# A change to a kernel

A Trainium2 kernel in raw Bass. Each change is traced through the code before it is run; then its result is given, and at the end why.

## The inputs

From the reference program:

~~~python
D_MODEL = 1024
BATCH = 1
SEQ = 256
DEPTH = 2
GRID_W = 64
CTX_LEN = 256
NORM_EPS = 1e-6
ROPE_BASE = 10000.0
Q_BLOCK = 128
MLA_HEADS = 6
MLA_Q_RANK = 256
MLA_KV_RANK = 128
MLA_NOPE = 64
MLA_ROPE = 32
MLA_V = 64
MLA_WIDTH = MLA_HEADS * MLA_V
MLA_SCALE = (MLA_NOPE + MLA_ROPE) ** -0.5
SWA_HEADS = 6
SWA_KV_HEADS = 2
SWA_REP = SWA_HEADS // SWA_KV_HEADS
SWA_HEAD_DIM = 64
SWA_WINDOW = 128
SWA_WIDTH = SWA_HEADS * SWA_HEAD_DIM
SWA_SCALE = SWA_HEAD_DIM ** -0.5
CONV_CH = 256
CONV_K = 3
MIX_WIDTH = MLA_WIDTH + SWA_WIDTH + CONV_CH
IN_SPLITS = (MLA_Q_RANK, MLA_KV_RANK, MLA_ROPE, SWA_WIDTH, SWA_KV_HEADS * SWA_HEAD_DIM, SWA_KV_HEADS * SWA_HEAD_DIM, CONV_CH, CONV_CH, CONV_CH)
IN_WIDTH = sum(IN_SPLITS)
N_EXPERTS = 16
EXPERT_FF = 512
EC_CAPACITY_FACTOR = 2
N_MOD = 6
HEAD_DIM = 64
N_HEADS = 4
MIX_WIDTH_2 = N_HEADS * HEAD_DIM
N_BRANCH = 4
MASK_VALUE = -1e30
SB_QBLOCK = 128
RWKV_DECAY_LORA = 64
RWKV_AAA_LORA = 64
RWKV_MV_LORA = 32
RWKV_GATE_LORA = 128
def setup_inputs(seed=0):
    out = dict(first_inputs(seed))
    for name, value in second_inputs(seed + 1).items():
        if name != "x":
            out[name + "_2"] = value
    return out
def setup_inputs(seed=0):
    import zlib
    import numpy as np
    out = dict(_drawn_inputs(seed))
    spreads = {}
    factors = {'norm1_g': 2.764,
     'mla_q_norm_g': 8.0,
     'mla_kv_norm_g': 8.0,
     'swa_sink': 64.0,
     'norm2_g': 3.036,
     'rwkv_k_k_2': 6.447,
     'rwkv_gn_w_2': 6.118,
     'rwkv_gn_b_2': 6.445,
     'rwkv_v0_2': 5.288,
     'hgrn_gn_g_2': 6.519,
     'norm2_g_2': 2.851,
     'final_g_2': 8.002}
    for name, (base, spread) in spreads.items():
        noise = np.random.default_rng([zlib.crc32(name.encode()), seed]).standard_normal(out[name].shape)
        drawn = base * np.exp(spread * noise) if base else spread * noise
        out[name] = jnp.asarray(drawn.astype(out[name].dtype))
    for name, factor in factors.items():
        out[name] = (out[name] * factor).astype(out[name].dtype)
    return out
~~~

## The kernel

This version passes the check below. Parts that the changes do not touch are left out, as marked.

~~~python
import numpy as np
import concourse.bass as bass
from concourse import mybir
from contextlib import ExitStack
from itertools import chain, islice
F32 = mybir.dt.float32
U32 = mybir.dt.uint32
ALU = mybir.AluOpType
ACT = mybir.ActivationFunctionType
AX = mybir.AxisListType.X
P = 128
D = 1024
KD = D // P
S = 256
# ... lines 15 to 17 left out
L = 2
H1 = 6
NE, CAP, FF = 16, 32, 512
DFF = 2816
NF = DFF // P
# ... lines 23 to 25 left out
SLOT = 4096
RING = 3
LEVELS = 7
ROWS_AT_ONCE = 12
def constants():
    cols, at, width = ([], []), {}, [0, 0]
    def put(name, a, first=False):
# ... lines 33 to 36 left out
        at[name] = (first, width[first], a.shape[1])
# ... lines 38 to 47 left out
    for l in range(LEVELS):
        n = 2 ** l
        a, b = i[:, None] // n, i[None, :] // n
        lev.append((a // 2 == b // 2) & (a % 2 == 0) & (b % 2 == 1))
# ... lines 52 to 107 left out
class Book:
    def __init__(self):
        self.old, self.new = {}, {}
    def turn(self):
        self.old, self.new = self.new, {}
FAMILY = {w: family for family, words in {
# ... lines 114 to 116 left out
    "decays": ("bonus", "rk", "moved", "decayed", "exponents", "exponentials"), "turned": ("streams", "sinks", "cond"), "normed": ("unit", "raw"),
# ... lines 118 to 121 left out
class Signals:
    def __init__(self, engine, nc, ctx, book):
        self.engine, self.nc, self.ctx, self.book, self.sems, self.n = engine, nc, ctx, book, {}, {}
        self.last = None
    def sem(self, kind):
        kind = family(kind)
        if kind not in self.sems:
            self.sems[kind] = self.ctx.enter_context(self.nc.semaphore(f"{self.engine}_{kind}"))
            self.n[kind] = 0
        return self.sems[kind]
    def mark(self, *key):
        s, kind = self.sem(key[0]), family(key[0])
        self.n[kind] += 1
        self.book.new[(self.engine,) + key] = self.n[kind]
        self.last = (kind, self.n[kind])
        return s, 1
    def at(self, *key):
        return self.sem(key[0]), self.book.old.get((self.engine,) + key, 1)
    def now(self, kind):
        return self.sem(kind), self.n[family(kind)]
    def close(self, tag):
        self.book.new[("join", self.engine, tag)] = self.last
    def closed(self, tag):
        kind, n = self.book.old.get(("join", self.engine, tag)) or ("chain", 0)
        return (self.sem(kind), n) if n else None
def program(nc, A, out, book):
    ctx = ExitStack()
    with ctx:
        def sb(name, n):
            return ctx.enter_context(nc.sbuf_tensor(name, [P, n], F32))
        def sem(name):
# ... lines 153 to 159 stand in the diff
        V, SC, PE = nc.vector, nc.scalar, nc.tensor
        ring = sb("ring", RING * SLOT)
        x = sb("x", KD * T2)[:, :].rearrange("p (k t) -> p k t", k=KD)
        h = sb("h", KD * T2)[:, :].rearrange("p (k t) -> p k t", k=KD)
        cst = sb("cst", N_BOTH)
        vec = sb("vec", 256)
        mods = sb("mods", 2 * 96)[:, :].rearrange("p (l m s) -> p l m s", l=L, s=2)
        stat = sb("stat", 160)
        rstd = sb("rstd", T2)
        wa2 = sb("wa2", L * 256)[:, :].rearrange("p (l n) -> p l n", l=L)
# ... lines 170 to 175 left out
        AR = max(AR1 + n_first, 25096)
        arena = sb("arena", AR)
        o = AR1
        cst1 = arena[:, o:o + N_FIRST]
        o += N_FIRST
        uq = arena[:, o:o + L * 1152].rearrange("p (l k n) -> p l k n", l=L, k=2)
        o += L * 1152
        ukv = arena[:, o:o + L * 768].rearrange("p (l n) -> p l n", l=L)
        o += L * 768
        rtr = arena[:, AR - L * 128:AR].rearrange("p (l k e) -> p l k e", l=L, k=KD)
        sinkb = arena[:, o:o + L * 12].rearrange("p (l n) -> p l n", l=L)
        o += L * 12
        COND_AT, COND_N = 2 * ROWS_AT_ONCE - 2, 2 * ROWS_AT_ONCE + 30
        cond32 = arena[:, o:o + COND_N * KD].rearrange("p (k n) -> p k n", k=KD)
        cond_rows = [arena[:, AR1 - 1024:AR1 - 512], arena[:, AR1 - 512:AR1]]
        assert o + COND_N * KD <= AR - L * 128
        banks = [ctx.enter_context(nc.psum_tensor(f"bank{i}", [P, 512], F32)) for i in range(8)]
        def C(name):
            first, a, n = CONST_AT[name]
            return (cst1 if first else cst)[:, a:a + n]
# ... lines 196 to 203 left out
        def tiles(off, n, w):
            return arena[:, off:off + n * w].rearrange("p (n w) -> p n w", n=n)
        def flat(a):
            return a.rearrange("p c t -> p (c t)")
        def mm(o, lhsT, rhs, k, n):
            return PE.matmul(o, lhsT, rhs, start=(k == 0), stop=(k == n - 1))
        turn, rotating = [0], [7]
        holder = [None] * 8
        def got(*key):
            return (scalar if ("scalar",) + key in book.old else vector).at(*key)
        def take(pe, *key):
            if key[0] == "hgrn_scores":
                b = 6 + key[-1]
            elif key[0] == "mods_rows":
                b = 7
            elif key[0] == "tokens":
                b = 4 + 2 * key[1] + key[2]
            elif key == ("mean", "final2"):
                b = 3
            else:
                b = turn[0] % rotating[0]
                turn[0] += 1
            if holder[b]:
                pe.wait_ge(*got(*holder[b]))
                if holder[b][0] == "expert_down":
                    pe.wait_ge(*vector.at(*holder[b]))
            holder[b] = key
            book.new[("bank",) + key] = b
            return banks[b]
        def keep_busy(pe, n):
            b = take(pe, "idle", turn[0])
            for _ in range(2 * n):
                mm(b[:, 0:2 * P], ones, cst[:, 0:2 * P], 0, 1)
            holder[(turn[0] - 1) % rotating[0]] = None
        def bank(*key):
            return banks[book.old.get(("bank",) + key, 0)]
        def join(me, eng, tag):
            me.close(tag)
            for s in (tensor, scalar, vector):
                value = s.closed(tag)
# ... lines 244 to 252 stand in the diff
            home.append(best)
            holder_before.append(holds[best])
            fills.append(sum(a == best for a in home))
            holds[best] = n
        def w_chunk(src, k, n):
            stream.append((src.rearrange("(k p) n -> p k n", p=P), k, n))
            settle([*range(RING)] + [CONST_SLOT] * first_block[0])
        def expert_homes(l, e):
            return [*range(RING), CONST_SLOT, *(FREED if l == L - 1 and e else ())]
        def run_chunk(l, e, src, k, n):
            stream.append((src.rearrange("(p k) n -> p k n", p=P), k, n))
            settle(expert_homes(l, e))
# ... lines 265 to 270 left out
        def ada_slot(l, i):
            return ADA_AT[l].index(i) + l * ADA_CUT[1] if i in ADA_AT[l] else None
# ... lines 273 to 276 left out
        def ada_chunk(l, i):
            w_chunk(A["ada_w"][l, :, i * 512:(i + 1) * 512], KD, 512)
        last_expert, ffn_at, first_block[0] = [], [], True
        for i in range(ADA_FIRST):
            ada_chunk(0, i)
        for l in range(L):
            for c, (a, b) in enumerate(IN1):
                w_chunk(A["w_in"][l, :, a:b], KD, b - a)
# ... lines 285 to 288 left out
            for i in range(2):
                w_chunk(A["w_o"][l, :, i * 512:(i + 1) * 512], KD, 512)
            for e in range(NE):
                run_chunk(l, e, A["exp_w_gate"][l, e], KD, FF)
                run_chunk(l, e, A["exp_w_up"][l, e], KD, FF)
                stream.append((A["exp_w_down"][l, e].rearrange("(h p b) n -> p h b n", h=2, b=2), FF // P, D))
                settle(expert_homes(l, e) if e else [STORE_SLOT])
            last_expert.append(len(stream) - 1)
        first_block[0] = False
        for l in range(L):
            for a, b in IN2:
                w_chunk(A["w_in_2"][l, :, a:b], KD, b - a)
            for i in range(2):
                for br in range(4):
                    a = 3584 + br * D + i * 512
                    w_chunk(A["w_in_2"][l, :, a:a + 512], KD, 512)
            for i in range(2):
                w_chunk(A["w_branch_2"][l].rearrange("b k n -> (b k) n")[:, i * 512:(i + 1) * 512], 8, 512)
            for i in range(2):
                w_chunk(A["w_out_2"][l, :, i * 512:(i + 1) * 512], KD, 512)
            ffn_at.append(len(stream))
            for i in range(6):
                n = min(512, DFF - i * 512)
# ... lines 312 to 328 stand in the diff
        def next_weights(pe):
            n = at[0]
            at[0] += 1
            pe.wait_ge(loaded[home[n]], 16 * fills[n])
            return slot(n)
        def chunk_read():
            book.new[("used", at[0] - 1)] = tensor.last
        eps, warmed = stat[:, 100:101], stat[:, 102:103]
        stage = arena[:, 12288:12672].rearrange("p (s c) -> p s c", c=P)
        xtok = arena[:, 8192:8192 + 4096].rearrange("p (s j d) -> p s j d", s=2, j=2)
# ... lines 339 to 391 left out
        def start_scalar(act):
# ... lines 393 to 395 left out
            for k in range(KD):
                act.wait_ge(*tensor.at("streams", 1, k))
                SC.activation(x[:, k, S:T2], bank("streams", 1, k)[:, 0:S], ACT.Copy).then_inc(*scalar.mark("streams", 1, k))
# ... lines 399 to 409 left out
        def rows_tensor(pe, l, i):
            first, n = ada_group(l, i)
            w, r = next_weights(pe), i - first
            if r == 0:
                take(pe, "mods_rows", l, first)
# ... lines 415 to 419 left out
            chunk_read()
        def rows_scalar(act, l, i):
            first, n = ada_group(l, i)
            if i < first + n - 1:
                return
            if first:
                act.wait_ge(*tensor.at("mods", l, 0))
            act.wait_ge(*tensor.at("mods_rows", l, i))
            SC.activation(cond_rows[l], banks[7][:, :], ACT.Copy).then_inc(*scalar.mark("mods_rows", l, first))
        def ada_tensor(pe, l, i):
            first, n = ada_group(l, i)
            if i < first + n - 1:
                return
            pe.wait_ge(*scalar.at("mods_rows", l, first))
# ... lines 434 to 436 left out
            last.then_inc(*tensor.mark("mods", l, first))
        def ada_vector(dve, l, i):
            first, n = ada_group(l, i)
            if i < first + n - 1:
                return
            dve.wait_ge(*tensor.at("mods", l, first))
# ... lines 443 to 445 left out
            for s in range(2):
                V.tensor_tensor(dst[:, :, :, s], src[:, :, :, s], bias, ALU.add).then_inc(*vector.mark("mods", l, first))
# ... lines 448 to 500 left out
        def unit_vector(dve, T, tag, gain=None, dst=None, then=None, ahead=None):
# ... lines 502 to 505 left out
            for k in range(KD):
                if gain is None:
                    V.tensor_tensor(h[:, k, 0:T], x[:, k, 0:T], rstd[:, 0:T], ALU.mult).then_inc(*vector.mark("unit", tag, k))
                else:
                    V.scalar_tensor_tensor((h if dst is None else dst)[:, k, 0:T], x[:, k, 0:T], gain(k), rstd[:, 0:T], ALU.mult, ALU.mult)\
# ... lines 511 to 515 left out
        raw = h[:, :, S:T2]
        both_gain, both_square, eps2 = stat[:, 128:136], stat[:, 136:144], stat[:, 104:105]
        square_rows = arena[:, 10240:10240 + KD * P].rearrange("p (k n) -> p k n", k=KD)
# ... lines 519 to 533 left out
        def raw_vector(dve, tag, k, gain, made):
            dve.wait_ge(*made)
            V.tensor_scalar(raw[:, k, :], x[:, k, 0:S], gain(k), None, ALU.mult).then_inc(*vector.mark("raw", tag, k))
        def m_gain(tag):
            if tag == "final2":
                return lambda k: vc("final_g_2", k)
            return lambda k: vc("norm1_g_2" if tag[0] == "m1" else "norm2_g_2", 8 * tag[1] + k)
# ... lines 541 to 543 left out
        def modulation_vector(dve, l, gname, sc):
            dve.wait_ge(*vector.now("mods"))
            V.scalar_tensor_tensor(gcol, mods[:, l, sc:sc + 8, :], 1.0,
                                   vc(gname, 8 * l, 8).unsqueeze(2).broadcast_to((P, 8, 2)), ALU.add, ALU.mult)\
             .then_inc(*vector.mark("modulation", 2 * l + (sc > 8)))
            dve.wait_ge(*vector.now("modulation"))
        def project_tensor(pe, w, c0, n, T, key, parts=None, fresh=None):
# ... lines 551 to 555 left out
                last = mm(ps, w[:, k, c0:c0 + n], h[:, k, 0:T], k, KD)
            last.then_inc(*tensor.mark(*key))
        def project_raw_tensor(pe, w, c0, ps, key, tag):
            for k in range(KD):
                pe.wait_ge(*vector.at("raw", tag, k))
                last = mm(ps, w[:, k, c0:c0 + P], raw[:, k, :], k, KD)
            return last
        def out_vector(dve, dst, src, *key):
            dve.wait_ge(*tensor.at(*key))
            V.tensor_copy(dst, src).then_inc(*vector.mark(*key))
# ... lines 566 to 571 stand in the diff
        def rotate_vector(dve, q, cos, sin, K, key):
            dve.wait_ge(*tensor.at(*key))
            ps = bank(*key)[K, 0:S]
            V.tensor_tensor(ps, ps, sin, ALU.mult).then_inc(*vector.mark("chain"))
            link(dve, V.tensor_tensor(q, q, cos, ALU.mult))
            V.tensor_tensor(q, q, ps, ALU.add).then_inc(*vector.mark(*key))
        def attend_tensor(pe, heads, prob, probT, tag, between=None):
            def scores(i):
                q, keys, nk = heads[i][0:3]
                for j in range(2):
# ... lines 582 to 611 left out
        def attend_vector(dve, heads, prob, probT, tag, between=None):
            def stats(i):
                nk, mask, sink, scale = heads[i][2], heads[i][6], heads[i][7], heads[i][8]
                nx, nm, es = (stat[:, 32 + 8 * (i % 2) + 2 * n:34 + 8 * (i % 2) + 2 * n] for n in range(3))
                for j in range(2):
                    dve.wait_ge(*tensor.at("scores", tag, i, j))
                    b = bank("scores", tag, i, j)
                    if mask is not None:
# ... lines 620 to 622 left out
                nsk = sink.broadcast_to((P, 2))
                V.scalar_tensor_tensor(nm, nx, scale, nsk, ALU.mult, ALU.min).then_inc(*vector.mark("maxima", tag, i))
                dve.wait_ge(*vector.now("maxima"))
                V.tensor_tensor(es, nm, nsk, ALU.subtract).then_inc(*vector.mark("sunk", tag, i))
# ... lines 627 to 714 left out
        def hybrid_tensor(pe, l):
# ... lines 716 to 773 left out
            first, w = at[0], []
# ... lines 775 to 784 left out
                        book.new[("used", first + i)] = tensor.last
# ... lines 786 to 881 left out
        def hybrid_scalar(act, l):
# ... lines 883 to 909 left out
            for i in range(H1):
                SC.activation(k96[HI, i, :], krb[HI, 0, :], ACT.Copy).then_inc(*scalar.mark("chain"))
            join(scalar, act, ("heads", l))
            SC.activation(mix[:, 6:8, 0:TQ], cv[:, :, 0:TQ], ACT.Copy).then_inc(*scalar.mark("chain"))
# ... lines 914 to 1018 left out
        def expert_tensor(pe, l, e):
# ... lines 1020 to 1023 left out
            for which in ("expert_gate", "expert_up"):
# ... lines 1025 to 1036 left out
                last.then_inc(*tensor.mark(which, l, e))
# ... lines 1038 to 1151 left out
        def moe_vector(dve, l):
# ... lines 1153 to 1165 left out
            V.tensor_tensor(a, lg, wide_mx, ALU.subtract).then_inc(*vector.mark("logits", l))
# ... lines 1167 to 1181 left out
            for half in range(2):
                for s in range(NS):
                    for j in range(2):
                        V.tensor_tensor(sel[l][s][j][:, 8 * half:8 * half + 8, :],
                                        posT[l][:, j, s, 8 * half:8 * half + 8].unsqueeze(2).broadcast_to((P, 8, CAP)),
                                        C("slots").unsqueeze(1).broadcast_to((P, 8, CAP)), ALU.is_equal).then_inc(*vector.mark("sel", l, s, half))
# ... lines 1188 to 1235 left out
        pool0 = o
# ... lines 1237 to 1290 left out
        def stick_vector(dve, l):
# ... lines 1292 to 1297 left out
            V.tensor_tensor(E2, E2, C("stick").unsqueeze(1).broadcast_to((P, 4, 512)), ALU.mult).then_inc(*vector.mark("stick_keep", l))
# ... lines 1299 to 1409 left out
        def logits_vector(dve):
            l0, l1 = vc("hgrn_lb_logits_2", 0, 2), vc("hgrn_lb_logits_2", 2, 2)
            link(dve, V.tensor_tensor(top, l0, l1, ALU.max))
            V.tensor_tensor(e0, l0, top, ALU.subtract).then_inc(*vector.mark("chain"))
            V.tensor_tensor(e1, l1, top, ALU.subtract).then_inc(*vector.mark("hgrn_lb"))
        def hgrn_vector(dve, l):
# ... lines 1416 to 1434 left out
            for c in range(2):
                V.tensor_tensor_scan(B_h[:, c, :], ones[:, 0:1].broadcast_to((P, S)), D_h[:, c, :], 0.0, ALU.mult, ALU.add).then_inc(*vector.mark("chain"))
            dve.wait_ge(*vector.now("chain"))
            yield
            for lev in range(LEVELS + 1):
# ... lines 1440 to 1445 left out
                V.tensor_tensor(D4[:, :, :, 0:half], mid, B4[:, :, :, 0:half], ALU.subtract).then_inc(*vector.mark("chain"))
                V.tensor_tensor(D4[:, :, :, half:n], B4[:, :, :, half:n], mid, ALU.subtract).then_inc(*vector.mark("hgrn_decay", l, lev))
# ... lines 1448 to 1617 left out
        level_masked, identity_added = sem("level_masked"), sem("identity_added")
        def rwkv_pool(pool, l):
# ... lines 1620 to 1624 left out
            for lev in range(LEVELS):
                if lev:
                    pool.wait_ge(*tensor.at("NT_T", l, lev - 1, 1))
                if lev == 1:
                    pool.wait_ge(level_masked, LEVELS * l + 1)
                    for par in range(2):
                        nc.gpsimd.tensor_tensor(TT[:, par * 512:(par + 1) * 512].rearrange("p (u t) -> p u t", u=4),
                                                NL[par].rearrange("p (u t) -> p u t", u=4),
                                                ident.unsqueeze(1).broadcast_to((P, 4, P)), ALU.add).then_inc(identity_added, 1)
# ... lines 1634 to 1639 left out
        def rwkv_vector(dve, l):
# ... lines 1641 to 1681 left out
            m2 = mid.rearrange("p (c j) -> p c j", c=2)
# ... lines 1683 to 1685 left out
            V.tensor_tensor(ld, rt, ld, ALU.subtract).then_inc(*vector.mark("exponents", l))
# ... lines 1687 to 1701 left out
            for name, dst, a, bq, m in pairs(W):
                for par in range(2):
                    dve.wait_ge(*tensor.at("pairs", l, name, par))
                    V.tensor_tensor(dst[:, par * 512:(par + 1) * 512].rearrange("p (u t) -> p u t", u=4),
                                    bank("pairs", l, name, par)[:, :].rearrange("p (u t) -> p u t", u=4),
                                    C(m).unsqueeze(1).broadcast_to((P, 4, P)), ALU.mult).then_inc(*vector.mark("pairs", l, name, par))
# ... lines 1708 to 1751 left out
        def rwkv_scalar(act, l):
            W = rwkv_buffers()
            act.wait_ge(vector.sem("shifted_r"), book.old.get(("vector", "shifted_67", l), 1))
# ... lines 1755 to 1757 left out
            for dst, w_, src, sl, bias in LORA:
# ... lines 1759 to 1763 left out
                else:
                    SC.activation(W[dst], halves(b), ACT.Copy).then_inc(*scalar.mark("lora", l, dst))
# ... lines 1766 to 1935 left out
        def mixer_vector(dve, l):
            if l:
                unit_vector(dve, S, ("m1", l), m_gain(("m1", l)))
            else:
                dve.wait_ge(*scalar.at("mean", ("m1", 0)))
                link(dve, V.reciprocal(rstd[:, 0:S], rstd[:, 0:S]))
                for k in range(KD):
                    V.tensor_tensor(h[:, k, 0:S], raw[:, k, :], rstd[:, 0:S], ALU.mult).then_inc(*vector.mark("normed", ("m1", 0), k))
# ... lines 1944 to 2018 left out
        hid = arena[:, 0:NF * S].rearrange("p (f t) -> p f t", f=NF)
        def after_ffn(l):
            return ("m1", l + 1) if l < L - 1 else "final2"
        FAST = [(i, which) for i in range(1, 6) for which in range(2)]
        MOVED = P // 2 * KD
        token_sums = [arena[:, pool0 + 6144 + n * MOVED:pool0 + 6144 + (n + 1) * MOVED].rearrange("p (k t) -> p k t", k=KD // 2) for n in range(4)]
        def quarters(i):
            return min(4, NF - 4 * i) // 2
# ... lines 2027 to 2029 left out
        def weight_sums(n, i):
            c = quarters(i) * P
            o = pool0 + n % 2 * 3072
            return [arena[:, o + m * 1024:o + m * 1024 + 4 * c].rearrange("p (k n) -> p k n", k=4) for m in range(3)]
        def kept(n, i):
            o, c = pool0 + 8192 + n % 2 * 1024, quarters(i) * P
            return [arena[:, o + m * 256:o + m * 256 + c].rearrange("p (m t) -> p m t", t=P) for m in range(4)]
        def part_of(b, i):
            return b[:, 0:quarters(i) * P].rearrange("p (m t) -> p m t", t=P)
        up_sums = arena[:, pool0 + 10240:pool0 + 11264].rearrange("p (f t) -> p f t", t=S)
        def weight_sums_vector(dve, l, n):
            i, which = FAST[n]
            m = ffn_at[l] + 2 * i + which
            (b11, b12), (b21, b22) = weight_quarters(slot(m), i)
            t1, t2, t4 = weight_sums(n, i)
            dve.wait_ge(loaded[home[m]], 16 * fills[m])
            if n >= 2:
                dve.wait_ge(*tensor.at("product", l, n - 2, 4))
            V.tensor_tensor(t1, b12, b11, ALU.subtract).then_inc(*vector.mark("weights", l, n, 1))
            V.tensor_tensor(b12, b22, b12, ALU.subtract).then_inc(*vector.mark("weights", l, n, 3))
            dve.wait_ge(*vector.now("weights"))
            V.tensor_tensor(t2, b22, t1, ALU.subtract).then_inc(*vector.mark("weights", l, n, 2))
            dve.wait_ge(*vector.now("weights"))
            V.tensor_tensor(t4, b21, t2, ALU.subtract).then_inc(*vector.mark("weights", l, n, 4))
        def token_sums_vector(dve, l):
            s1, s2, s3, s4 = token_sums
            (a11, a12), (a21, a22) = [[h[:, 4 * b:4 * b + 4, a * P:(a + 1) * P] for b in range(2)] for a in range(2)]
            dve.wait_ge(*vector.now("normed"))
            V.tensor_tensor(s1, a21, a22, ALU.add).then_inc(*vector.mark("token_sums", l, 1))
            V.tensor_tensor(s3, a11, a21, ALU.subtract).then_inc(*vector.mark("token_sums", l, 3))
            dve.wait_ge(*vector.now("token_sums"))
            V.tensor_tensor(s2, s1, a11, ALU.subtract).then_inc(*vector.mark("token_sums", l, 2))
            dve.wait_ge(*vector.now("token_sums"))
            V.tensor_tensor(s4, a12, s2, ALU.subtract).then_inc(*vector.mark("token_sums", l, 4))
        def products_tensor(pe, l, n):
            i, which = FAST[n]
            (b11, b12), (b21, b22) = weight_quarters(next_weights(pe), i)
            t1, t2, t4 = weight_sums(n, i)
            t3 = b12
            s1, s2, s3, s4 = token_sums
            def product(p, w, tokens):
                b = take(pe, "product", l, n, p)
                for m in range(quarters(i)):
                    for k in range(4):
                        last = mm(b[:, m * P:(m + 1) * P], w[:, k, m * P:(m + 1) * P], tokens[:, k, :], k, 4)
                last.then_inc(*tensor.mark("product", l, n, p))
            first, second = h[:, :, 0:P], h[:, :, P:S]
            product(1, b11, first[:, 0:4])
            product(2, b21, first[:, 4:8])
            pe.wait_ge(*vector.at("token_sums", l, 4))
            pe.wait_ge(*vector.at("weights", l, n, 2))
            product(6, t2, s2)
            product(5, t1, s1)
            product(3, b22, s4)
            product(7, t3, s3)
            pe.wait_ge(*vector.at("weights", l, n, 4))
            product(4, t4, second[:, 4:8])
            chunk_read()
        def products_scalar(act, l, n):
            i, which = FAST[n]
            f, nf = 4 * i, 2 * quarters(i)
            act.wait_ge(*tensor.at("product", l, n, 1))
            if n >= 2:
                act.wait_ge(*vector.at("product", l, n - 2, 2))
            SC.activation(kept(n, i)[0], part_of(bank("product", l, n, 1), i), ACT.Copy).then_inc(*scalar.mark("product", l, n, 1))
            if which == 0:
                act.wait_ge(*vector.at("product", l, n, 4))
                SC.activation(hid[:, f:f + nf, :], hid[:, f:f + nf, :], ACT.Silu).then_inc(*scalar.mark("ffn_gate", l, f))
        def products_vector(dve, l, n):
            i, which = FAST[n]
            c, f = quarters(i), 4 * i
            p1, u2, u3, u4 = kept(n, i)
            g = hid[:, f:f + 2 * c]
            dst = up_sums[:, 0:2 * c] if which else g
            def add(o, a, p, free=True):
                dve.wait_ge(*tensor.at("product", l, n, p))
                V.tensor_tensor(o, a, part_of(bank("product", l, n, p), i), ALU.add).then_inc(*vector.mark("product" if free else "partial", l, n, p))
            dve.wait_ge(*scalar.at("product", l, n, 1))
            add(dst[:, 0:c, 0:P], p1, 2)
            add(u2, p1, 6)
            dve.wait_ge(*vector.now("product"))
            add(u4, u2, 5, free=False)
            dve.wait_ge(*vector.now("partial"))
            add(dst[:, c:2 * c, 0:P], u4, 3)
            add(u3, u2, 7)
            dve.wait_ge(*vector.now("product"))
            if which:
                dve.wait_ge(*scalar.at("ffn_gate", l, f))
                V.tensor_tensor(g[:, :, 0:P], g[:, :, 0:P], dst[:, :, 0:P], ALU.mult).then_inc(*vector.mark("ffn_up", l, f, 0))
            add(dst[:, c:2 * c, P:S], u3, 5)
            add(dst[:, 0:c, P:S], u3, 4)
            if which:
# ... lines 2122 to 2127 stand in the diff
                for which in ("ffn_gate", "ffn_up"):
                    if i:
                        products_tensor(pe, l, 2 * (i - 1) + (which == "ffn_up"))
                        continue
                    w = next_weights(pe)
                    for m in range(0, nf, 2):
                        b = take(pe, which, l, 4 * i + m)
                        for q in range(2):
                            if which == "ffn_gate" and i == 0:
                                last = project_raw_tensor(pe, w, (m + q) * P, b[:, q * S:(q + 1) * S], (which, l, m), ("m2", l))
                                continue
                            for k in range(KD):
                                if which == "ffn_up" and i == m == q == 0:
                                    pe.wait_ge(*got("normed", ("m2", l), k))
                                last = mm(b[:, q * S:(q + 1) * S], w[:, k, (m + q) * P:(m + q + 1) * P], h[:, k, 0:S], k, KD)
                        last.then_inc(*tensor.mark(which, l, 4 * i + m))
                        if which == "ffn_gate" and i == m == 0:
                            mean_tensor(pe, S, ("m2", l))
                    chunk_read()
# ... lines 2147 to 2151 left out
                PE.matmul(sums[:, 0:2], ident, no_sums, start=True, stop=False)
            def turn_out(d):
                pe.wait_ge(*vector.at("raw", "final2", d))
                for j in range(2):
                    last = PE.transpose(tokens[j][d // 4][:, d % 4 * P:(d % 4 + 1) * P], raw[:, d, j * P:(j + 1) * P], ident)
                    if d % 4 == 3:
                        last.then_inc(*tensor.mark("tokens", j, d // 4))
                pe.wait_ge(*scalar.at("squares", "final2", d))
                for j in range(2):
                    last = PE.matmul(sums[:, j:j + 1], squared(S, "final2", d)[:, j * P:(j + 1) * P], ones[:, 0:1],
# ... lines 2162 to 2177 stand in the diff
        def ffn_vector(dve, l):
            unit_vector(dve, S, ("m2", l), m_gain(("m2", l)))
            for f in (0, 2):
                dve.wait_ge(*tensor.at("ffn_gate", l, f))
                V.tensor_tensor(halves(bank("ffn_gate", l, f)), halves(bank("ffn_gate", l, f)),
                                rstd[:, 0:S].unsqueeze(1).broadcast_to((P, 2, S)), ALU.mult).then_inc(*vector.mark("gate_scaled", l, f))
            token_sums_vector(dve, l)
            weight_sums_vector(dve, l, 0)
            for f in (0, 2):
                dve.wait_ge(*scalar.at("ffn_gate", l, f))
                dve.wait_ge(*tensor.at("ffn_up", l, f))
                a = hid[:, f:f + 2, :]
                V.tensor_tensor(a, a, halves(bank("ffn_up", l, f)), ALU.mult).then_inc(*vector.mark("ffn_up", l, f))
# ... lines 2191 to 2198 stand in the diff
            join(vector, dve, ("ffn", l))
        def ffn_scalar(act, l):
            root_scalar(act, S, ("m2", l))
            for f in (0, 2):
                act.wait_ge(*vector.at("gate_scaled", l, f))
                SC.activation(hid[:, f:f + 2, :], halves(bank("ffn_gate", l, f)), ACT.Silu).then_inc(*scalar.mark("ffn_gate", l, f))
# ... lines 2205 to 2210 stand in the diff
            join(scalar, act, ("ffn", l))
        otok = arena[:, 0:2048].rearrange("p (j d) -> p j d", j=2)
        token_scale, no_sums = stat[:, 106:108], stat[:, 108:110]
        vec_list = []
        for name, n in VECS:
            r, a = vcol[name], A[name]
            if len(a.shape) == 3:
                a = a.rearrange("a b c -> (a b c)")
            elif len(a.shape) == 2:
                a = a.rearrange("a b -> (a b)")
            a = a.rearrange("(r c) -> r c", c=P)
            assert r // P == (r + n - 1) // P
            vec_list.append((stage[r % P:r % P + n, r // P, :], a))
        rest_list = vec_list[3:] + [(sink_row[:, 0:12], A["swa_sink"].rearrange("a b -> (a b)").rearrange("(o n) -> o n", o=1))]
        late_list = [(cst1, A["consts"][:, N_BOTH:N_BOTH + N_FIRST])]
        second_list = []
        for l in range(L):
            late_list += [
                (uq[:, l], A["mla_w_uq"][l].rearrange("(k p) n -> p k n", p=P)),
                (ukv[:, l], A["mla_w_ukv"][l]),
                (rtr[:, l], A["router_w"][l].rearrange("(k p) n -> p k n", p=P)),
            ]
            second_list += [
                (wa2[0:64, l], A["rwkv_w2_2"][l]),
                (wa2[64:128, l], A["rwkv_a2_2"][l]),
                (g2w[:, l], A["rwkv_g2_2"][l]),
            ]
        third_list = [(cst[:, N_START:N_BOTH], A["consts"][:, N_START:N_BOTH])]
        second_list += [(v1w, A["rwkv_v1_2"][0].rearrange("(k p) n -> p k n", p=P)), (v2w[0:32, :], A["rwkv_v2_2"][0])]
        def loads_scalar(act):
            act.dma_start(cst[:, 0:N_START], A["consts"][:, 0:N_START]).then_inc(const_loaded, 16)
            act.dma_start(stage[0:8, 2, :], A["c"].rearrange("a (r c) -> (a r) c", c=P)).then_inc(cond_loaded, 16)
            act.dma_start(stage[8:16, 2, :], A["c_ctx"].rearrange("(r c) -> r c", c=P)).then_inc(cond_loaded, 16)
            for s, name in ((1, "ctx"), (0, "x")):
                act.dma_start(xtok[:, s], A[name][0].rearrange("(j p) d -> p j d", p=P)).then_inc(tokens_loaded, 16)
# ... lines 2246 to 2249 left out
        def late_loads_sync(sp):
            for dst, src in late_list:
                sp.dma_start(dst, src).then_inc(late_loaded, 16)
        def second_loads_sync(sp):
            for dst, src in second_list:
                sp.dma_start(dst, src).then_inc(second_loaded, 16)
        with nc.Block() as block:
# ... lines 2257 to 2305 left out
            def _(sp):
                def load(n):
                    sp.dma_start(load_slot(n), stream[n][0]).then_inc(loaded[home[n]], 16)
                def wait_used(n):
                    kind, v = book.old.get(("used", n)) or ("mods_rows", 1)
                    sp.wait_ge(tensor.sem(kind), v)
                for n in range(len(stream)):
                    if holder_before[n] is not None:
                        wait_used(holder_before[n])
                    if home[n] == STORE_SLOT or home[n] in FREED and fills[n] == 1:
                        for s in (tensor, scalar, vector):
# ... lines 2317 to 2322 stand in the diff
                    if n == SECOND_AT:
                        second_loads_sync(sp)
                    if n == last_expert[L - 1] + 2:
                        wait_used(max(m for m in range(n + 1) if home[m] == CONST_SLOT))
                        for dst, src in third_list:
                            sp.dma_start(dst, src).then_inc(second_loaded, 16)
                for j in range(2):
                    sp.wait_ge(*vector.at("tokens", j, 0))
                    sp.wait_ge(*scalar.at("tokens", j, 1))
                    sp.dma_start(out[0, j * P:(j + 1) * P, :], otok[:, j]).then_inc(stored, 16)
                sp.wait_ge(stored, 32)
            @block.gpsimd
            def _(pool):
# ... lines 2336 to 2341 left out
                for l in range(L):
                    rwkv_pool(pool, l)
                    sum_pool(pool, S, ("m2", l))
                    if l < L - 1:
                        sum_pool(pool, S, after_ffn(l))
_INS = ["x", "c", "ctx", "c_ctx", "ada_w", "ada_b", "norm1_g", "w_in", "mla_q_norm_g", "mla_w_uq", "mla_kv_norm_g",
# ... lines 2348 to 2351 left out
        "w_ffn_gate_2", "w_ffn_up_2", "w_ffn_down_2", "final_g_2"]
def kernel(**inputs):
# ... lines 2354 to 2357 left out
    book = Book()
    for _ in range(2):
        nc = _bacc.Bacc("TRN2", target_bir_lowering=False, num_devices=1)
        A = {n.removeprefix("in_"): nc.dram_tensor(n, a.shape, mybir.dt.from_np(a.dtype), kind="ExternalInput").ap()
             for n, a in arrays.items()}
        out = nc.dram_tensor("out", (1, S, D), F32, kind="ExternalOutput").ap()
        program(nc, A, out, book)
        book.turn()
    r = _run(nc, [arrays], core_ids=[0])
    return r.results[0]["out"]
~~~

## The check

Each version is built for the chip and then run in the instruction-level simulator with its race detector on. The run must end, and the outputs must be finite and agree with the reference within bounds. A version can fail by a data race, a semaphore race, a deadlock, NaN or inf, wrong values, a read of memory that it has not written, or a refusal by the build. The simulator fills memory that was never written with NaN and refuses most reads of bytes that still belong to an earlier tile.

## Change 1, to the kernel above

~~~diff
--- before.py
+++ after.py
@@ -153,7 +153,7 @@
             return ctx.enter_context(nc.semaphore(name))
         tensor, scalar, vector = (Signals(n, nc, ctx, book) for n in ("tensor", "scalar", "vector"))
         gpsimd = Signals("gpsimd", nc, ctx, book)
-        loaded = [sem(f"slot_loaded_{i}") for i in range(RING + 5)]
+        loaded = [sem(f"slot_loaded_{i}") for i in range(RING + 6)]
         const_loaded, cond_loaded, tokens_loaded, vec_loaded, rest_loaded, late_loaded, second_loaded, stored = (
             sem(n) for n in ("const_loaded", "cond_loaded", "tokens_loaded", "vec_loaded", "rest_loaded", "late_loaded",
                              "second_loaded", "stored"))
@@ -244,9 +244,9 @@
                 if value:
                     eng.wait_ge(*value)
         stream, used, first_block = [], {}, [True]
-        CONST_SLOT, STORE_SLOT, SPARE_SLOT, TAIL_SLOT, TOKEN_SLOT = range(RING, RING + 5)
+        CONST_SLOT, STORE_SLOT, SPARE_SLOT, TAIL_SLOT, TOKEN_SLOT, DOWN_SLOT = range(RING, RING + 6)
         FREED = (SPARE_SLOT, TAIL_SLOT, TOKEN_SLOT)
-        holds, holder_before, fills, home = [None] * (RING + 5), [], [], []
+        holds, holder_before, fills, home = [None] * (RING + 6), [], [], []
         def settle(homes):
             n = len(home)
             best = min(homes, key=lambda a: -1 if holds[a] is None else holds[a])
@@ -312,17 +312,18 @@
                 w_chunk(A["w_ffn_gate_2"][l, :, i * 512:i * 512 + n], KD, n)
                 w_chunk(A["w_ffn_up_2"][l, :, i * 512:i * 512 + n], KD, n)
             for i in range(KD):
-                w_chunk(A["w_ffn_down_2"][l, :, i * P:(i + 1) * P], NF, P)
+                stream.append((A["w_ffn_down_2"][l, :, i * P:(i + 1) * P].rearrange("(k p) n -> p k n", p=P), NF, P))
+                settle([*range(RING), DOWN_SLOT])
         def load_slot(n):
             src, k, w = stream[n]
             dst = slot(n)
             return dst.rearrange("p (h b) n -> p h b n", h=src.shape[1]) if len(src.shape) == 4 else dst
-        STORE_AT = 12288
+        STORE_AT, DOWN_AT = 12288, 21512
         def slot(n):
             src, k, w = stream[n]
             base = {CONST_SLOT: cst[:, N_START:N_START + SLOT], STORE_SLOT: arena[:, STORE_AT:STORE_AT + SLOT],
                     SPARE_SLOT: arena[:, AR1:AR1 + SLOT], TAIL_SLOT: arena[:, AR1 + SLOT:AR1 + 2 * SLOT],
-                    TOKEN_SLOT: arena[:, SLOT:2 * SLOT]}
+                    TOKEN_SLOT: arena[:, SLOT:2 * SLOT], DOWN_SLOT: arena[:, DOWN_AT:DOWN_AT + NF * P]}
             flat_ = base[home[n]] if home[n] in base else ring[:, home[n] * SLOT:(home[n] + 1) * SLOT]
             return flat_[:, 0:k * w].rearrange("p (k n) -> p k n", k=k)
         at = [0]
@@ -566,6 +567,18 @@
         def out_scalar(act, dst, src, *key, func=ACT.Copy, **kw):
             act.wait_ge(*tensor.at(*key))
             SC.activation(dst, src, func, **kw).then_inc(*scalar.mark(*key))
+        def halves_ahead_vector(dve, key, weights, spare):
+            b11, b12, b21, b22 = weights
+            V.tensor_tensor(b12, b22, b12, ALU.subtract).then_inc(*vector.mark("weights", key, 3))
+            dve.wait_ge(*vector.now("weights"))
+            V.tensor_tensor(spare, b12, b11, ALU.add).then_inc(*vector.mark("weights", key, 2))
+        def halves_later_vector(dve, key, weights, spare):
+            b11, b12, b21, b22 = weights
+            dve.wait_ge(*vector.at("weights", key, 2))
+            dve.wait_ge(*tensor.at("product", key, 1))
+            V.tensor_tensor(b11, b22, spare, ALU.subtract).then_inc(*vector.mark("weights", key, 1))
+            dve.wait_ge(*tensor.at("product", key, 2))
+            V.tensor_tensor(b21, b21, spare, ALU.subtract).then_inc(*vector.mark("weights", key, 4))
         def rotate_tensor(pe, q, rot, K, key):
             b = take(pe, *key)
             mm(b[K, 0:S], rot, q, 0, 1).then_inc(*tensor.mark(*key))
@@ -2122,6 +2135,96 @@
                 dve.wait_ge(*vector.now("product"))
                 V.tensor_tensor(g[:, :, P:S], g[:, :, P:S], dst[:, :, P:S], ALU.mult).then_inc(*vector.mark("ffn_up", l, f))
                 book.new[("vector", "ffn_up", l, f + 2)] = vector.n["ffn"]
+        PAIRS, HF = 3, NF // 2
+        down_tokens = [hid[:, b * HF:(b + 1) * HF, a * P:(a + 1) * P] for a in range(2) for b in range(2)]
+        down_sums = [arena[:, pool0 + n * HF * P:pool0 + (n + 1) * HF * P].rearrange("p (k t) -> p k t", k=HF) for n in range(4)]
+        def down_weights(l, n):
+            first, second = (slot(ffn_at[l] + 12 + 2 * n + i) for i in range(2))
+            return [w[:, a * HF:(a + 1) * HF, :] for a in range(2) for w in (first, second)]
+        def down_spare(n):
+            o = pool0 + 6144 if n % 2 else 8192
+            return arena[:, o:o + HF * P].rearrange("p (k n) -> p k n", k=HF)
+        def down_kept(n):
+            o = DOWN_AT + NF * P + n % 2 * 3 * P
+            return [arena[:, o + i * P:o + (i + 1) * P] for i in range(3)]
+        def down_ahead_vector(dve, l, n):
+            for m in (ffn_at[l] + 12 + 2 * n, ffn_at[l] + 13 + 2 * n):
+                dve.wait_ge(loaded[home[m]], 16 * fills[m])
+            halves_ahead_vector(dve, ("down", l, n), down_weights(l, n), down_spare(n))
+        def down_later_vector(dve, l, n):
+            halves_later_vector(dve, ("down", l, n), down_weights(l, n), down_spare(n))
+        def down_tokens_vector(dve, l, early):
+            a11, a12, a21, a22 = down_tokens
+            s1, s2, s3, s4 = down_sums
+            if early:
+                dve.wait_ge(*vector.now("ffn_up"))
+                V.tensor_tensor(s3, a11, a21, ALU.subtract).then_inc(*vector.mark("token_sums", "down", l, 3))
+                return
+            V.tensor_tensor(s1, a21, a22, ALU.add).then_inc(*vector.mark("token_sums", "down", l, 1))
+            dve.wait_ge(*vector.now("token_sums"))
+            V.tensor_tensor(s2, s1, a11, ALU.subtract).then_inc(*vector.mark("token_sums", "down", l, 2))
+            dve.wait_ge(*vector.now("token_sums"))
+            V.tensor_tensor(s4, a12, s2, ALU.subtract).then_inc(*vector.mark("token_sums", "down", l, 4))
+        FIRST_BANK, SECOND_BANK = (1, 2, 7, 4), (5, 6, 3)
+        def down_part(l, n, i):
+            which = FIRST_BANK if i in FIRST_BANK else SECOND_BANK
+            o = which.index(i) * P
+            return bank("down_first" if which is FIRST_BANK else "down_second", l, n)[:, o:o + P]
+        def down_tensor(pe, l, n):
+            key = ("down", l, n)
+            first, second = next_weights(pe), next_weights(pe)
+            b11, b12, b21, b22 = down_weights(l, n)
+            a11, a12, a21, a22 = down_tokens
+            s1, s2, s3, s4 = down_sums
+            def product(b, o, w, a):
+                for k in range(HF):
+                    last = mm(b[:, o * P:(o + 1) * P], w[:, k, :], a[:, k, :], k, HF)
+                return last
+            b = take(pe, "down_first", l, n)
+            if n == 0:
+                pe.wait_ge(*vector.at("ffn_up", l, 8, 0))
+            product(b, 0, b11, a11).then_inc(*tensor.mark("product", key, 1))
+            if n == 0:
+                pe.wait_ge(*vector.at("ffn_up", l, 20, 0))
+            product(b, 1, b21, a12).then_inc(*tensor.mark("product", key, 2))
+            pe.wait_ge(*vector.at("token_sums", "down", l, 3))
+            pe.wait_ge(*vector.at("weights", key, 2))
+            product(b, 2, b12, s3)
+            pe.wait_ge(*vector.at("weights", key, 4))
+            product(b, 3, b21, a22).then_inc(*tensor.mark("down_first", l, n))
+            b = take(pe, "down_second", l, n)
+            pe.wait_ge(*vector.at("token_sums", "down", l, 1))
+            product(b, 0, b11, s1)
+            pe.wait_ge(*vector.at("token_sums", "down", l, 2))
+            product(b, 1, down_spare(n), s2)
+            pe.wait_ge(*vector.at("token_sums", "down", l, 4))
+            product(b, 2, b22, s4).then_inc(*tensor.mark("down_second", l, n))
+            book.new[("used", at[0] - 2)] = tensor.last
+            chunk_read()
+        def down_first_vector(dve, l, n):
+            u, u2, u4 = down_kept(n)
+            d = 2 * n
+            x11, x21, x2 = x[:, d, 0:P], x[:, d, P:S], x[:, d:d + 2, P:S]
+            dve.wait_ge(*tensor.at("down_first", l, n))
+            V.tensor_tensor(x11, x11, down_part(l, n, 2), ALU.add).then_inc(*vector.mark("added", l))
+            V.tensor_tensor(x2, x2, down_part(l, n, 7).unsqueeze(1).broadcast_to((P, 2, P)), ALU.add).then_inc(*vector.mark("added", l))
+            dve.wait_ge(*scalar.at("down_kept", l, n))
+            dve.wait_ge(*vector.now("added"))
+            V.tensor_tensor(x11, x11, u, ALU.add).then_inc(*vector.mark("added", l))
+            V.tensor_tensor(x21, x21, down_part(l, n, 4), ALU.add).then_inc(*vector.mark("down_first", l, n))
+        def down_second_vector(dve, l, n):
+            u, u2, u4 = down_kept(n)
+            d = 2 * n
+            x21, x12, xd = x[:, d, P:S], x[:, d + 1, 0:P], x[:, d + 1, 0:S].rearrange("p (a t) -> p a t", a=2)
+            dve.wait_ge(*tensor.at("down_second", l, n))
+            dve.wait_ge(*vector.at("down_first", l, n))
+            V.tensor_tensor(u2, u, down_part(l, n, 6), ALU.add).then_inc(*vector.mark("added", l))
+            V.tensor_tensor(x12, x12, down_part(l, n, 3), ALU.add).then_inc(*vector.mark("added", l))
+            dve.wait_ge(*vector.now("added"))
+            V.tensor_tensor(u4, u2, down_part(l, n, 5), ALU.add).then_inc(*vector.mark("down_second", l, n))
+            V.tensor_tensor(x21, x21, u2, ALU.add).then_inc(*vector.mark("ffn_down", l, d))
+            dve.wait_ge(*vector.now("down_second"))
+            V.tensor_tensor(xd, xd, u4.unsqueeze(1).broadcast_to((P, 2, P)), ALU.add).then_inc(*vector.mark("ffn_down", l, d + 1))
         def ffn_tensor(pe, l):
             for i in range(6):
                 nf = min(4, NF - 4 * i)
@@ -2162,16 +2265,21 @@
                                      start=False, stop=d == KD - 1 and j == 1)
                 if d == KD - 1:
                     last.then_inc(*tensor.mark("mean", "final2"))
-            for d in range(KD):
+            for n in range(PAIRS):
+                down_tensor(pe, l, n)
+                if l == L - 1 and n:
+                    turn_out(2 * n - 2)
+                    turn_out(2 * n - 1)
+            for d in range(2 * PAIRS, KD):
                 w = next_weights(pe)
                 b = take(pe, "ffn_down", l, d)
                 for k in range(NF):
-                    if d == 0 and k % 2 == 0:
-                        pe.wait_ge(*vector.at("ffn_up", l, k))
                     last = mm(b[:, 0:S], w[:, k, :], hid[:, k, :], k, NF)
                 last.then_inc(*tensor.mark("ffn_down", l, d))
                 chunk_read()
-                if l == L - 1 and d:
+                if l == L - 1:
+                    if d == 2 * PAIRS:
+                        turn_out(d - 2)
                     turn_out(d - 1)
             if l == L - 1:
                 turn_out(KD - 1)
@@ -2191,8 +2299,22 @@
             for n in range(len(FAST)):
                 if n + 1 < len(FAST):
                     weight_sums_vector(dve, l, n + 1)
+                else:
+                    down_ahead_vector(dve, l, 0)
                 products_vector(dve, l, n)
-            for d in range(KD):
+            down_tokens_vector(dve, l, True)
+            down_later_vector(dve, l, 0)
+            down_tokens_vector(dve, l, False)
+            for n in range(PAIRS):
+                if n + 1 < PAIRS:
+                    down_ahead_vector(dve, l, n + 1)
+                down_first_vector(dve, l, n)
+                down_second_vector(dve, l, n)
+                for d in (2 * n, 2 * n + 1):
+                    raw_vector(dve, after_ffn(l), d, m_gain(after_ffn(l)), vector.at("ffn_down", l, d))
+                if n + 1 < PAIRS:
+                    down_later_vector(dve, l, n + 1)
+            for d in range(2 * PAIRS, KD):
                 dve.wait_ge(*tensor.at("ffn_down", l, d))
                 V.tensor_tensor(x[:, d, 0:S], x[:, d, 0:S], bank("ffn_down", l, d)[:, 0:S], ALU.add).then_inc(*vector.mark("ffn_down", l, d))
                 raw_vector(dve, after_ffn(l), d, m_gain(after_ffn(l)), vector.now("ffn_down"))
@@ -2205,6 +2327,9 @@
             for n in range(len(FAST)):
                 products_scalar(act, l, n)
             for d in range(KD):
+                if d % 2 == 0 and d < 2 * PAIRS:
+                    act.wait_ge(*tensor.at("down_first", l, d // 2))
+                    SC.activation(down_kept(d // 2)[0], down_part(l, d // 2, 1), ACT.Copy).then_inc(*scalar.mark("down_kept", l, d // 2))
                 if d == KD - 1:
                     SC.activation(warmed, eps, ACT.Sqrt).then_inc(*scalar.mark("warm"))
                 squares_scalar(act, S, after_ffn(l), d, vector.at("ffn_down", l, d))
@@ -2317,6 +2442,8 @@
                             value = s.closed(("mixed", L - 1 if home[n] in FREED or fills[n] == L else 0))
                             if value:
                                 sp.wait_ge(*value)
+                    if home[n] == DOWN_SLOT:
+                        sp.wait_ge(*vector.at("raw", ("m2", int(n > ffn_at[1])), KD - 1))
                     load(n)
                     if n == LATE_AT:
                         late_loads_sync(sp)
~~~

### Trace

1. Hunks in order.
- `loaded` and `holds` grow from `RING + 5` to `RING + 6`, adding `DOWN_SLOT`.
- Down-projection chunks settle on `[*range(RING), DOWN_SLOT]`. `DOWN_AT = 21512`, 22·128 = 2816 columns, ends at 24328.
- `halves_ahead_vector` and `halves_later_vector` edit weights in place, with one spare.
- New down helpers: `down_sums`, `down_spare`, `down_kept`, kinds `down_first`, `down_second`, `down_kept`, `added`.
- `ffn_tensor`, `ffn_vector`, `ffn_scalar`: outputs d = 0..5 go in three pairs; d = 6, 7 stay plain.
- SP: an extra wait before a `DOWN_SLOT` load.

2. Does the algebra hold? Chunk 2n gives b11 and b21; chunk 2n+1 gives b12 and b22. `b12` becomes t3 = b22−b12. The spare is t3+b11 = t2. `b11` becomes b22−t2 = b12−b11 = t1. `b21` becomes b21−t2 = −t4. Tokens: s1 = a21+a22, s2 = s1−a11, s3 = a11−a21, s4 = a12−s2.
`FIRST_BANK = (1, 2, 7, 4)` matches b11·a11, b21·a12, t3·s3, −t4·a22. `SECOND_BANK = (5, 6, 3)` matches t1·s1, t2·s2, b22·s4.
Outputs: x11 gets p2+p1; x21 gets p7+p4+u2; x12 gets p3+u4; x22 gets p7+u4, with u2 = p1+p6 and u4 = u2+p5. These are the four Winograd results, signs included.

3. Are raw weights read before they are overwritten? Tensor product 1 reads b11, product 2 reads b21. Vector waits `tensor.at("product", key, 1)` before writing b11 and `key, 2` before b21. Tensor waits `weights` 2 before t3, which is marked after 3, and 4 before −t4, t1 and the spare. The mark order 3, 2, 1, 4 is monotone in one counter. Closed by those waits.

4. Which slots and fills? FFN chunks f..f+11 turn over three ring slots. Down 0 takes `DOWN_SLOT` (held None at l = 0, the oldest holder at l = 1). Downs 1, 2, 3 take the slots of f+9, f+10, f+11. Down 4 returns to `DOWN_SLOT`; 5, 6, 7 reuse those of 1, 2, 3.
`down_ahead_vector(0)` runs before `products_vector(9)` and needs downs 0 and 1. Down 1 needs chunk f+9, FAST n = 7, which is finished because vector has passed `products_vector(8)`. For n = 1, down 3 needs n = 9's last product, already waited by `add(..., u3, 4)`. For n = 2, downs 4 and 5 need `down_second` 0, already waited. No cycle appears.
Both chunks get a `used` entry: `at[0] - 2` by hand and `at[0] - 1` by `chunk_read`. Every vector edit precedes that tensor mark through `weights` 4.

5. Is `DOWN_SLOT` free at its load? SP waits `vector.at("raw", ("m2", int(n > ffn_at[1])), KD - 1)`: 0 for the first layer, 1 for the second. Earlier FFN loads already need chunks used after that point, so the wait adds no deadlock. Mixer uses of this range stand in omitted lines, though x at that point depends on the mixer's output projection.

6. Do the scratch areas collide? `down_sums` covers pool0..pool0+5632, over `weight_sums` (up to +6144). The odd spare, pool0+6144..+7552, lies over `token_sums`. Vector writes both after tensor's product 4 of n = 9. The even spare parses as absolute 8192..9600, above `hid` (ends 5632). The value of pool0 and the address behind `squared` are not printed, so overlap there cannot be decided. Spare 0 is rewritten for n = 2 only after `down_second_vector(0)` waited for the tensor. `down_kept` runs 24328..25096, exactly within the `AR` minimum.

7. Is `hid` complete before it is read? Product 1 waits `("ffn_up", l, 8, 0)`: blocks 8 to 11 of the first tokens, enough for a11 (0 to 10). Product 2 waits f = 20, which completes a12. s3 follows `vector.now("ffn_up")`, and tensor waits s3 before p7 and so before a22. Covered.

8. Are the updates of x ordered on vector? x11 and x2 carry `added`, waited before x11 += u. `down_second_vector` waits `down_first`, covering x11 and x21. u2 and x12 carry `added`, waited before u4 and x21 += u2. xd waits `down_second`, so u4 has landed. The scalar copy for n = 2 reuses n = 0's `kept`; tensor's `down_first` 2 follows `weights` of n = 2, issued after `down_second_vector(0)`. Closed.

9. PSUM recycling: `take` for a bank held by `down_first` waits vector's last add, and vector waited `scalar.at("down_kept", l, n)` before that add, so the scalar read is covered too. With three banks, n = 0 takes A, B; n = 1 C, A; n = 2 B, C. Each holder's release comes earlier in vector's program than anything blocked on it. Separate starts in one bank clear bits but not data, and each group ends before the next starts, as the Trainium skill's PSUM page allows.

10. Can two engines be in one bank at once? Scalar reads part 1 after tensor `down_first`. Vector's first two adds read parts 2 and 7 of the same bank after that same wait; the wait for `down_kept` comes only afterwards. So a ScalarE read and VectorE reads may overlap on one bank and all quadrants. The Trainium skill's PSUM page says such read pairs raise a collision on the chip. No bytes conflict, as both only read. `take` in the passing code waits scalar and vector separately for `expert_down`, which hints at two readers of one bank there, but its readers are not printed. This stays the one open suspicion.

11. Turn-out order in l = 1: after n = 1 outputs 0, 1; after n = 2 outputs 2, 3; at d = 6 outputs 4, 5; at d = 7 output 6; then 7. Each `raw` and square needs only vector and scalar work whose tensor inputs were issued earlier. All eight appear once.

12. Operands and names: each vector add has at most one PSUM input, fp32, and step-0 broadcasts serve only as inputs. The new kinds may add a few semaphores; the family table and the total are not printed.

13. Weighing: algebra, slots, waits and recycling close. The riskiest access is the unordered pair of PSUM reads in `down_first_vector` and the scalar copy. It is a possible bank conflict on the chip, yet read against read with no value at stake. Release of that bank is closed by `dve.wait_ge(*scalar.at("down_kept", l, n))`. The forecast is a pass, with a PSUM bank conflict the main alternative.

Verdict before the run: it passes the check (chance of passing: 60 in 100).

### Result

The version failed with a data race.

~~~text
PsumBankConflict: PSUM bank conflict (core 0): DVE READ(bank1) and the earlier Activation READ(bank1) both use PSUM bank 1, partitions 0-31, and nothing orders them: the earlier instruction is Activation instruction #697 and engine DVE is only synchronized with Activation instructions through #696.
Prior Instruction I-14719 : ACT Activation wait:S[tensor_down]>=1 out=[dt.float32@arena_set+24328:[[25096, 128], [1, 128]]] in=[dt.float32@bank1_set:[[512, 128], [1, 128]], 0, 1, 0] func=ActivationFunctionType.Copy  update:S[scalar_down]++1
Current Instruction I-12364 : DVE TensorTensor wait:S[tensor_down]>=1 out=[dt.float32@x_set:[[4096, 128], [1, 128]]] in=[dt.float32@x_set:[[4096, 128], [1, 128]], dt.float32@bank1_set+128:[[512, 128], [1, 128]]] op=AluOpType.add  update:S[vector_added]++1
~~~

## Trying a fix

Step 10 found it: DVE I-12364 adds `down_part(l, n, 2)` at `bank1_set+128`, while Activation I-14719 copies part 1 to arena 24328. Both wait only for `tensor_down`. The `down_kept` wait must precede both early adds; the `x2` add has the same slip.

~~~diff
--- before.py
+++ after.py
@@ -2207,7 +2207,7 @@
             x11, x21, x2 = x[:, d, 0:P], x[:, d, P:S], x[:, d:d + 2, P:S]
             dve.wait_ge(*tensor.at("down_first", l, n))
+            dve.wait_ge(*scalar.at("down_kept", l, n))
             V.tensor_tensor(x11, x11, down_part(l, n, 2), ALU.add).then_inc(*vector.mark("added", l))
             V.tensor_tensor(x2, x2, down_part(l, n, 7).unsqueeze(1).broadcast_to((P, 2, P)), ALU.add).then_inc(*vector.mark("added", l))
-            dve.wait_ge(*scalar.at("down_kept", l, n))
             dve.wait_ge(*vector.now("added"))
             V.tensor_tensor(x11, x11, u, ALU.add).then_inc(*vector.mark("added", l))
~~~

With the wait first, every VectorE access to the `down_first` bank follows the scalar copy, for each pair and both layers. No deadlock is added: the two adds now behind the wait produce only `added`, which vector alone waits for, and the copy needs only `down_first` and earlier work. The second bank has vector as its only reader. The remaining risk is a hidden overlap of scratch areas, since `pool0` and the `squared` buffers are not printed. Chance of passing: 83 in 100.

The patched version passed the check.

The run confirms that moving the `down_kept` wait cures the conflict; the patched version was not run on a chip. It adds no needless order: both adds read the bank that the copy reads. The kept wait on `tensor.at("down_first", l, n)` is now implied by the scalar copy's own wait. It gives up only the overlap of the copy with the first two adds, which the bank rule forbids. The printed code shows no further place to mend.

## Why change 1 failed

The Trainium skill's PSUM page has the deciding rule: two engines must not be in one bank and 32-partition quadrant at once, disjoint columns and two reads included. On a chip, overlapping reads raise the collision error, and that page measured mostly wrong data for colliding readers. Before the change, `ffn_vector` alone evacuated each `ffn_down` bank, in one add, so no second reader needed ordering.

The trace in hindsight. Step 10 found the exact pair and then let it go. It said "No bytes conflict, as both only read", and step 13 said "read against read with no value at stake". Step 10 took from the PSUM page that such read pairs collide, but not that colliding readers mostly get wrong data, so values were at stake. The check reports the conflict as a data race, and step 10 had already read the order of the waits rightly.

Step 13's sentence that the `down_kept` wait closes the release of that bank is true, but in its old place the wait did nothing for the two adds before it, so it was no ground for a pass. Step 9's use of it for the bank's release is sound, and holds in the patched version too.

To carry over. When a change lets two engines access one PSUM bank in the same 32-partition quadrant, check that waits, direct or through another engine, order the accesses of the one against those of the other. A shared wait on the matmul leaves two readers unordered, and disjoint columns or read-only access do not excuse it.
